# A change to a kernel

A Trainium2 kernel in raw Bass. Each change is traced through the code before it is run; then its result is given, and at the end why.

## The inputs

From the reference program:

~~~python
D_MODEL = 1024
BATCH = 1
SEQ = 1024
DEPTH = 1
CHUNK = 64
Q_BLOCK = 128
DIFF_HEADS = 4
DIFF_DH = 64
DIFF_QK_W = DIFF_HEADS * 2 * DIFF_DH
DIFF_V_W = DIFF_HEADS * 2 * DIFF_DH
GLA_HEADS = 4
GLA_DK = 64
GLA_DV = 128
GLA_QK_W = GLA_HEADS * GLA_DK
GLA_V_W = GLA_HEADS * GLA_DV
GLA_RANK = 16
GLA_GATE_NORM = 16.0
IN_WIDTHS = (DIFF_QK_W, DIFF_QK_W, DIFF_V_W,
             GLA_QK_W, GLA_QK_W, GLA_V_W, GLA_V_W, GLA_RANK,
             D_MODEL, D_MODEL)
IN_WIDTH = sum(IN_WIDTHS)
N_EXPERTS = 32
TOP_K = 4
D_FF = D_MODEL
SWIGLU_LIMIT = 7.0
SWIGLU_ALPHA = 1.702
MOE_BLOCK = 128
N_MOD = 6
EPS = 1e-6
kernel_name = 'hybrid_diffattn_gla_moe_block'
_drawn_inputs = setup_inputs
def setup_inputs(seed: int = 0) -> dict:
    key = jax.random.key(seed)
    ks = jax.random.split(key, 26)
    f32 = jnp.float32
    L, D, E, F = DEPTH, D_MODEL, N_EXPERTS, D_FF
    def nrm(k, shape, scale):
        return jax.random.normal(k, shape, f32) * scale
    return {
        'x': nrm(ks[0], (BATCH, SEQ, D), 1.0),
        'c': nrm(ks[1], (BATCH, D), 1.0),
        'w_ada': nrm(ks[2], (L, D, N_MOD * D), D ** -0.5),
        'b_ada': nrm(ks[3], (L, N_MOD * D), 0.02),
        'norm1_g': 1.0 + nrm(ks[4], (L, D), 0.1),
        'w_in': nrm(ks[5], (L, D, IN_WIDTH), D ** -0.5),
        'lambda_q1': nrm(ks[6], (L, DIFF_DH), 0.1),
        'lambda_k1': nrm(ks[7], (L, DIFF_DH), 0.1),
        'lambda_q2': nrm(ks[8], (L, DIFF_DH), 0.1),
        'lambda_k2': nrm(ks[9], (L, DIFF_DH), 0.1),
        'diff_norm_g': 1.0 + nrm(ks[10], (L, 2 * DIFF_DH), 0.1),
        'w_alpha_up': nrm(ks[11], (L, GLA_RANK, GLA_QK_W), GLA_RANK ** -0.5),
        'b_alpha': nrm(ks[12], (L, GLA_QK_W), 0.1),
        'gla_norm_g': 1.0 + nrm(ks[13], (L, GLA_DV), 0.1),
        'w_branch_diff': nrm(ks[14], (L, DIFF_V_W, D), DIFF_V_W ** -0.5),
        'w_branch_gla': nrm(ks[15], (L, GLA_V_W, D), GLA_V_W ** -0.5),
        'w_out': nrm(ks[16], (L, D, D), D ** -0.5),
        'norm2_g': 1.0 + nrm(ks[17], (L, D), 0.1),
        'w_router': nrm(ks[18], (L, D, E), D ** -0.5),
        'b_router': nrm(ks[19], (L, E), 0.01),
        'w_gate_up': nrm(ks[20], (L, E, D, 2 * F), D ** -0.5),
        'b_gate_up': nrm(ks[21], (L, E, 2 * F), 0.01),
        'w_down': nrm(ks[22], (L, E, F, D), F ** -0.5),
        'b_down': nrm(ks[23], (L, E, D), 0.01),
        'final_norm_g': 1.0 + nrm(ks[24], (D,), 0.1),
    }
def setup_inputs(seed=0):
    import zlib
    import numpy as np
    out = dict(_drawn_inputs(seed))
    spreads = {}
    factors = {'lambda_q1': 125.968,
     'lambda_k2': 142.472,
     'b_gate_up': 8.0,
     'b_down': 8.0,
     'lambda_k1': 5.047}
    for name, (base, spread) in spreads.items():
        noise = np.random.default_rng([zlib.crc32(name.encode()), seed]).standard_normal(out[name].shape)
        drawn = base * np.exp(spread * noise) if base else spread * noise
        out[name] = jnp.asarray(drawn.astype(out[name].dtype))
    for name, factor in factors.items():
        out[name] = (out[name] * factor).astype(out[name].dtype)
    return out
~~~

## The kernel

This version passes the check below. Parts that the changes do not touch are left out, as marked.

~~~python
import math
from contextlib import ExitStack
import concourse.bass as bass
from concourse import mybir
F32 = mybir.dt.float32
F32R = mybir.dt.float32r
I32 = mybir.dt.int32
U32 = mybir.dt.uint32
ALU = mybir.AluOpType
ACT = mybir.ActivationFunctionType
AX = mybir.AxisListType.X
P = 128
D = 1024
SEQ = 1024
KT = D // P
NT = SEQ // P
CHUNK = 64
HEADS = 4
# ... lines 19 to 21 left out
NE = 32
# ... lines 23 to 29 left out
N = 512
# ... lines 31 to 34 left out
LIST = SEQ
NO_ROW = 8191
LIST_WORDS = 3
# ... lines 38 to 46 left out
    def __init__(self, eng, sem, base=0):
        self.eng, self.sem, self.base, self.n = eng, sem, base, 0
# ... lines 49 to 58 left out
def next_offset(nc):
    return -(-nc.sbuf_base // 32) * 32
def three(pe, out, a, w, first, last):
    pe.matmul(out, a[0], w[0], start=first, stop=False)
    pe.matmul(out, a[0], w[1], start=False, stop=False)
    return pe.matmul(out, a[1], w[0], start=False, stop=last)
def phase_modulate(nc, m):
    sem, sb = m.sem, m.scoped
    HALF = KT // 2
# ... lines 68 to 70 left out
    SMALL = C_ROWS + VEC_ROWS + KT + 2
# ... lines 72 to 74 left out
        cols = sb(ctx, "small_columns", [P, SMALL], F32)
# ... lines 76 to 78 left out
        xt = sb(ctx, "xt", [P, NT, D], F32)
# ... lines 80 to 87 left out
        ps = pv[:, 1, P:P + SMALL]
# ... lines 89 to 111 left out
        ahead_in = sem("m_ahead_in")
# ... lines 113 to 295 left out
    sem, sb = m.sem, m.scoped
    with ExitStack() as ctx:
        raw = m.win_raw
        wH = sb(ctx, "win_hi", [P, 2, KT, N], F32R)
        wL = sb(ctx, "win_lo", [P, 2, KT, N], F32R)
# ... lines 301 to 304 left out
        ps = m.psum(ctx, "ps1", [P, 4, N])
        pm = m.psum(ctx, "pm", [P, 2, N])
        g2 = wada[:, 0]
        raw_in = [sem(f"p_raw_in{i}") for i in range(2)]
        hi = sem("p_hi")
        lo = sem("p_lo")
        unit = sem("p_unit")
# ... lines 312 to 451 left out
def phase_attention(nc, m):
    sem, sb = m.sem, m.scoped
    G = 4
    with ExitStack() as ctx:
        raw = sb(ctx, "wg_raw", [P, KT, P], F32)
        wH = sb(ctx, "wg_hi", [P, 2, KT, P], F32R)
        wL = sb(ctx, "wg_lo", [P, 2, KT, P], F32R)
# ... lines 459 to 472 left out
        nrm = sb(ctx, "a_nrm", [P, 3, 2 * NT], F32)
# ... lines 474 to 477 left out
        pS = m.psum(ctx, "paS", [P, 2, SEQ])
        pT = m.psum(ctx, "paT", [P, SEQ])
# ... lines 480 to 482 left out
        on = at[:].rearrange("p (b j n) -> p b j n", b=2, j=G)
# ... lines 484 to 509 left out
        hi = sem("a_hi")
        lo = sem("a_lo")
        gate_in = sem("a_gate_in")
# ... lines 513 to 540 left out
        def _(sp):
# ... lines 542 to 547 left out
            def body(i):
                for b in range(2):
                    sp.wait_ge(pv, U * i + (b + 1) * NT)
                    rows = slice((2 * i + b) * P, (2 * i + b + 1) * P)
                    sp.dma_start(qT[:, b], m.qkT[0, rows, :]).then_inc(head_in[b], 16)
                    sp.dma_start(kT[:, b], m.qkT[1, rows, :]).then_inc(head_in[b], 16)
                    sp.dma_start(vh[:, b], m.by_token[0].rearrange("(t p) n -> p t n", p=P)[:, :, rows]).then_inc(head_in[b], 16)
                    if i == 0 and b == 0:
                        lambdas()
            head_pairs(sp, body)
        @block.gpsimd
        def _(pool):
# ... lines 560 to 571 left out
            for i0 in range(PAIRS):
                for k in range(PAIR_TILES):
# ... lines 574 to 580 left out
                    if k != LOW_RANK:
                        to = m.gatesT.rearrange("a r n -> (a r) n")[g * P:(g + 1) * P, u % 2 * N:(u % 2 + 1) * N]
# ... lines 583 to 586 left out
        def of(b, i):
            return b * NT + i
        @block.tensor
        def _(pe):
# ... lines 591 to 646 left out
            def body(i0):
                seq = [(b, i) for b in range(2) for i in range(NT)]
                for n in range(U + 1):
                    if n < U:
                        score_of(i0, *seq[n])
                    if n in FILLED:
                        gate_part(i0, FILLED.index(n), 0)
                    if n >= 1:
                        turn_of(i0, *seq[n - 1])
                    if n in FILLED:
                        gate_part(i0, FILLED.index(n), 1)
                    if n == U:
                        low_rank(i0)
                    if n >= 1:
                        value_of(i0, *seq[n - 1])
                for part in range(2):
                    gate_part(i0, TAIL[0], part)
                turn_out(i0, 0)
                gate_part(i0, TAIL[1], 0)
                turn_out(i0, 1)
                gate_part(i0, TAIL[1], 1)
                gate_part(i0, TAIL[2], 0)
                turn_out(i0, 2)
                gate_part(i0, TAIL[2], 1)
                turn_out(i0, 3)
            head_pairs(pe, body)
        @block.vector
        def _(dve):
# ... lines 675 to 701 left out
            def body(i0):
# ... lines 703 to 774 left out
        def _(act):
# ... lines 776 to 794 left out
            def body(i0):
# ... lines 796 to 813 left out
                def high_of(g):
                    act.wait_ge(turned_o, U // G * i0 + g + 3)
                    per = NT // G
                    to = m.aTH[:, 2 * i0 + g // per, g % per * G * P:(g % per + 1) * G * P]
# ... lines 818 to 838 left out
                act.activation(nrm[:, 1], nrm[:, 0], ACT.Ln, scale=1.0 / DV, bias=m.eps[:, 0:1]).then_inc(logd, 1)
                act.wait_ge(logd, i0 + 1)
                act.activation(nrm[:, 2], nrm[:, 1], ACT.Exp, scale=-0.5).then_inc(rstd, 1)
# ... lines 842 to 848 left out
            act.sem_inc(sumsq, 1)
            head_pairs(act, body)
def phase_gla(nc, m):
    sem, sb = m.sem, m.scoped
    HALF = NT // 2
    with ExitStack() as ctx:
# ... lines 855 to 862 left out
        allowed = sb(ctx, "g_allowed", [P, 2, P], I32)
# ... lines 864 to 872 left out
        sq = sb(ctx, "g_sq", [P, 2, HEADS, DV], F32)
        sums_of = sb(ctx, "g_sums_of", [P, NT, HEADS], F32)
# ... lines 875 to 882 stand in the diff
        pA = m.psum(ctx, "pA", [P, 2, 4, P])
        pO = m.psum(ctx, "pO", [P, 2, 4, P])
        pS = m.psum(ctx, "pS", [P, 4, P])
# ... lines 886 to 889 left out
        bd_out = sem("g_bd_out")
        once_in = sem("g_once_in")
        ahead_in = sem("g_ahead_in")
# ... lines 893 to 912 left out
        gated = sem("g_gated")
# ... lines 914 to 916 left out
        normed = sem("g_normed")
# ... lines 918 to 924 stand in the diff
            half = pZ[ts.start // HALF][:].rearrange("p a b n -> p (a b n)").rearrange("p (t n) -> p t n", t=HALF)
            return half[:, ts.start % HALF:ts.start % HALF + ts.stop - ts.start]
        pQ = (pT, pG)
        def tiles(eng, step):
            step(0, 0, None, None, True)
            for a in range(1, NT):
                step(a, a % 2, a - 1, 1 - a % 2, a < NT - 1)
            step(None, None, NT - 1, 1, False)
        @block.sync
# ... lines 934 to 947 stand in the diff
            for t in range(2, NT):
# ... lines 949 to 951 left out
                sp.wait_ge(gated, t)
                load_v(t, t % 2)
            sp.wait_ge(bd_out, 16)
        @block.gpsimd
        def _(pool):
# ... lines 957 to 962 left out
            for j in range(2):
                cols = slice(j * CHUNK, (j + 1) * CHUNK)
# ... lines 965 to 971 left out
            c.step(pool.affine_select(out=past[:], in_=past[:], compare_op=ALU.is_gt, fill=0.0, base=0, pattern=[[-1, P]], channel_multiplier=1))
# ... lines 973 to 979 stand in the diff
        @block.tensor
        def _(pe):
            def decays():
                pe.wait_ge(once_in, 16)
                pe.wait_ge(wup_in, 32)
                for t in range(NT):
                    to = pZ[t // HALF][:].rearrange("p a b n -> p (a b n)")[:, (t % HALF) * 256:(t % HALF + 1) * 256]
                    pe.matmul(to, lr[:, t * P:(t + 1) * P], wup[:], start=True, stop=True).then_inc(z_done, 1)
# ... lines 988 to 1005 left out
            def within(t, b):
                pe.wait_ge(v_in[b], 16 * (t - b) + 32)
                pe.wait_ge(masked, 2 * t + 4)
                pe.wait_ge(gated, t + 1)
                for h in range(HEADS):
                    pe.matmul(pO[:, h % 2, h // 2], att[:, b, h % 2, h // 2], gv[:, b, h], start=(h < 2), stop=False, skip_group_check=True)
            def between(t, b, j):
                rows = slice(j * CHUNK, (j + 1) * CHUNK)
                wait_apart(pe, state_done, 2 * (2 * t + j) + 2)
                for h in range(HEADS):
                    r = slice((h % 2) * DH, (h % 2 + 1) * DH)
                    pe.matmul(pO[rows, h % 2, h // 2], qsT[r, b, h // 2, rows], state[r, h // 2], start=False, stop=(h >= 2), skip_group_check=True)
                for h in range(HEADS):
                    r = slice((h % 2) * DH, (h % 2 + 1) * DH)
                    ins = pe.matmul(pS[r, h // 2], qs[rows, b, 2, h * DH:(h + 1) * DH], gv[rows, b, h], start=True, stop=True)
                ins.then_inc(delta, 1)
            def turn_out(t):
                pe.wait_ge(normed, t + 1)
                if t >= 2:
                    pe.wait_ge(lo, t - 1)
# ... lines 1026 to 1032 stand in the diff
                if a is not None:
# ... lines 1034 to 1039 stand in the diff
                    sums(a + 1)
# ... lines 1041 to 1054 stand in the diff
                for j, ts in enumerate(FIRST):
                    act.wait_ge(z_done, ts.stop)
# ... lines 1057 to 1059 left out
                for j, ts in enumerate(FIRST):
# ... lines 1061 to 1071 left out
            def copy_turned(a, b):
                act.wait_ge(turned, a + 1)
                act.activation(qsT[:, b], pT[:], ACT.Copy).then_inc(qsT_done, 1)
# ... lines 1075 to 1078 left out
            def high(t):
                act.wait_ge(turned_o, t + 1)
                act.activation(m.gTH[:, :, t * P:(t + 1) * P], pQ[t % 2][:].rearrange("p a n -> p (a n)").rearrange("p (h n) -> p h n", h=HEADS),
                               ACT.Copy, scale=m.cols[:, 1:2]).then_inc(hi, 1)
            def step(a, ab, t, tb, more):
                if a is not None:
                    copy_turned(a, ab)
                if t is not None:
# ... lines 1087 to 1105 stand in the diff
            dve.memset(state[:], 0.0).then_inc(state_done, 2)
            dve.sem_inc(masked, 2)
            dve.sem_inc(scaled_done, 1)
# ... lines 1109 to 1111 left out
            dve.tensor_tensor(bd3[2 * NE:3 * NE], bd[:], bd3[0:NE].bitcast(F32), ALU.subtract).then_inc(bd_lo, 1)
            def log_alpha(j):
# ... lines 1114 to 1121 stand in the diff
                dve.wait_ge(tile_in[b], 8 * (a - b) + 16)
                dve.wait_ge(exp_done, a + 2)
# ... lines 1124 to 1126 left out
            def mask(a, b):
                wait_apart(dve, scores, a + 1)
                for j in range(2):
                    dve.copy_predicated(att[:, b, j], allowed[:], pA[:, j, 0:2]).then_inc(masked, 1)
            def update(t, b, j):
                dve.wait_ge(delta, 2 * t + j + 1)
                for h2 in range(2):
                    dve.scalar_tensor_tensor(out=state[:, h2], in0=state[:, h2], scalar=dec[:, b, 2 * h2 + j:2 * h2 + j + 1], in1=pS[:, h2],
                                             op0=ALU.mult, op1=ALU.add).then_inc(state_done, 1)
            def gate(t, b):
                dve.wait_ge(squared, t + 1)
                dve.wait_ge(v_in[b], 16 * (t - b) + 32)
                dve.tensor_tensor(kept[:, t].rearrange("p (b a) n -> p a b n", a=2), pO[:, :, 0:2],
                                  gr[:, b].rearrange("p (b a n) -> p a b n", b=2, a=2), ALU.mult).then_inc(gated, 1)
            def sum_squares(t, b):
                dve.reduce_sum(sums_of[:, t], sq[:, b], axis=AX).then_inc(summed, 1)
            def norm(t):
                if t >= 2:
                    dve.wait_ge(turned_o, t - 1)
                dve.tensor_tensor(on[:, t % 2], kept[:, t], root[:, t].unsqueeze(2).to_broadcast([P, HEADS, DV]), ALU.mult).then_inc(normed, 1)
            def low(t):
                dve.wait_ge(hi, t + 1)
                cols = slice(t * P, (t + 1) * P)
                dve.scalar_tensor_tensor(out=m.gTL[:, :, cols],
                                         in0=pQ[t % 2][:].rearrange("p a n -> p (a n)").rearrange("p (h n) -> p h n", h=HEADS), scalar=m.cols[:, 1:2],
                                         in1=m.gTH[:, :, cols].bitcast(F32), op0=ALU.mult, op1=ALU.subtract).then_inc(lo, 1)
# ... lines 1153 to 1158 stand in the diff
                if a is not None:
                    mask(a, ab)
# ... lines 1161 to 1166 stand in the diff
            dve.reciprocal(root[:], root[:]).then_inc(inverse, 1)
            dve.wait_ge(inverse, 1)
# ... lines 1169 to 1171 left out
                    low(t - 1)
            low(NT - 1)
# ... lines 1174 to 1187 stand in the diff
        gate_in = [sem(f"b_gate_in{i}") for i in range(2)]
        whi = sem("b_whi")
        wlo = sem("b_wlo")
        unit = sem("b_unit")
        scaled = sem("b_scaled")
        summed = sem("b_summed")
        hi = sem("b_hi")
        lo = sem("b_lo")
# ... lines 1196 to 1285 stand in the diff
    r.idx = sb(ctx, name + "_idx", [P, 2, 8], U32)
    r.idf = sb(ctx, name + "_idf", [P, 2, 8], F32)
# ... lines 1288 to 1296 left out
    r.ps = m.psum(ctx, name + "_ps", [P, 4, P])
# ... lines 1298 to 1312 left out
def select_experts(dve, v, m, r, t, n):
# ... lines 1314 to 1317 left out
    dve.tensor_scalar(r.sh[:, b], r.top[:, b, 0:TOPK], r.top[:, b, 0:1], None, ALU.subtract).then_inc(r.shifted, 1)
# ... lines 1319 to 1329 left out
        ins = dve.tensor_tensor(m.so_far[:, t], m.so_far[:, t - 1], r.mask[:, b], ALU.add)
    else:
        ins = dve.tensor_copy(m.so_far[:, t], r.mask[:, b])
# ... lines 1333 to 1348 left out
        ins = dve.scalar_tensor_tensor(out=r.wc[:, b], in0=r.hot[:, b, k], scalar=w[:, k:k + 1], in1=r.wc[:, b], op0=ALU.mult, op1=ALU.add)
# ... lines 1350 to 1366 left out
def keep_weights(dve, v, m, r, t, n):
# ... lines 1368 to 1371 left out
    dve.tensor_tensor(low, r.ps[0:NE, 1], high.bitcast(F32), ALU.subtract).then_inc(r.wc_kept, 1)
# ... lines 1373 to 1381 left out
def turn_weights(pe, m, r, t, n):
# ... lines 1383 to 1385 left out
    pe.transpose(r.ps[0:NE, 1], r.wc[:, t % 2], m.ident[:]).then_inc(r.wc_out, 1)
def list_tokens(pool, m, r, t, n):
    b = t % 2
    pool.wait_ge(r.slots, n + 1)
    pool.wait_ge(r.entered, n + 1)
    for k in range(TOPK):
# ... lines 1392 to 1397 stand in the diff
    with ExitStack() as ctx:
        more = sb(ctx, "wo_raw", [P, 4 - OUT_AHEAD, D], F32)
        raw = [m.wo_ahead[:, k] if k < OUT_AHEAD else more[:, k - OUT_AHEAD] for k in range(4)]
        wH = sb(ctx, "wo_hi", [P, KT, D], F32R)
        wL = sb(ctx, "wo_lo", [P, KT, D], F32R)
        xt = sb(ctx, "o_x", [P, 2, D], F32)
        x2 = sb(ctx, "o_x2", [P, 2, D], F32)
        h2 = sb(ctx, "o_h2", [P, 2, D], F32)
        h2T = sb(ctx, "o_h2T", [P, D], F32)
        sq = sb(ctx, "o_sq", [P, D], F32)
        nrm = sb(ctx, "o_nrm", [P, NT, 4], F32)
        wr = sb(ctx, "o_wr", [P, KT, NE], F32)
        br = sb(ctx, "o_br", [P, NE], F32)
        ps = m.psum(ctx, "ps4", [P, 2, D])
        pT = m.psum(ctx, "pT4", [P, D])
        pL = m.psum(ctx, "pL4", [P, N])
        pads = sb(ctx, "o_pads", [P, NE * LIST // P // 2, LIST_WORDS], I32)
        eidi = sb(ctx, "o_eidi", [P, NE], I32)
        r = routing_tiles(m, ctx, "o", pL[:, P:P + NE])
        zero = sb(ctx, "o_zero", [P, D // 4], F32)
        warm = sb(ctx, "o_warm", [P, 1], F32)
        zeros = zero[:].unsqueeze(1).to_broadcast([P, 4, D // 4])
# ... lines 1420 to 1426 left out
        raw_in = [sem(f"o_raw_in{i}") for i in range(4)]
        x_in = [sem(f"o_x_in{i}") for i in range(2)]
        whi = sem("o_whi")
        wlo = sem("o_wlo")
        unit = sem("o_unit")
# ... lines 1432 to 1445 left out
        def _(sp):
            for k in range(KT):
                if k < OUT_AHEAD:
                    sp.sem_inc(raw_in[k], 16)
                    continue
                if k >= 4:
                    sp.wait_ge(wlo, k - 3)
                sp.dma_start(raw[k % 4], m.w_out[0, k * P:(k + 1) * P, :]).then_inc(raw_in[k % 4], 16)
# ... lines 1454 to 1609 left out
    sem, sb = m.sem, m.scoped
# ... lines 1611 to 1787 left out
def phase_experts(nc, m):
    sem, sb = m.sem, m.scoped
    KD = FC // P
    QG = 4
    with ExitStack() as ctx:
# ... lines 1793 to 1842 left out
        TOP, BOTTOM = slice(0, SMALL_BLOCK), slice(SMALL_BLOCK, P)
# ... lines 1844 to 1890 left out
            def body(r, U, two, final=False):
                here = expert_of(sp, r)
                there = None if final else expert_of(sp, r + 1)
                q4 = sp.snap(4 * r)
                for c in range(CH):
                    if final and not two and c == CH - 1:
                        first_sums(r)
                    for half in range(2):
                        wait_apart(sp, gu_lo_done, QG * q4 + QG * (c + 1) + (half + 1) * QG // 2)
                        if c == 0 or not final:
                            gu(here if c == 0 else there, (c + 3) % CH, (c + 1) % 2, half)
                        else:
                            sp.sem_inc(gu_in[(c + 1) % 2][half], 16)
                    wait_apart(sp, dn_lo_done, KD * q4 + KD * (c + 1))
                    if c < 2 or not final:
                        dn(here if c < 2 else there, (c + 2) % CH, c % 2)
                    else:
                        sp.sem_inc(dn_in[c % 2], 16)
                if two and final:
                    first_sums(r)
# ... lines 1911 to 1977 left out
            def body(r, U, two, first):
                B = kept(pool, U // 4)
                if not first:
                    scatter(B, r)
                pool.tensor_copy(dest[:, 0], dest[:, 1]).then_inc(dest_kept, 1)
                if first:
                    wait_apart(pool, gathered[1], 32)
                wait_apart(pool, gathered[0], 16 * r + 32)
                wait_apart(pool, dest_kept, 2 * r + 2)
                pool.tensor_copy(dest[:, 1], rows[:, :, 1:3]).then_inc(dest_kept, 1)
                wait_apart(pool, dest_kept, 2 * r + 3)
                fetch(r + 2)
                wait_apart(pool, pick_used, r + 1)
                choose(r + 1)
                wait_apart(pool, picked, 2 * r + 4)
                wait_apart(pool, rows_in, 32 * r + 96)
                wait_apart(pool, x_turned, 4 * r + 8)
                if two or first:
                    gather(1)
                gather(0)
                if two:
                    scatter_halves(B + 1, 16 if first else pool.snap(16 * r + halves_from))
                if two or first:
                    wait_apart(pool, gathered[1], 16 * r + 48)
# ... lines 2002 to 2053 left out
            def body(r, U, two, first):
                B = kept(pe, U // 4)
                q4 = kept(pe, 4 * r)
                ahead = two or first
                for l, c, s, last, (pc, ps) in units(two):
                    n = U + l
                    if c == 1 and not ahead:
                        pe.sem_inc(x_turned, 2)
                    pe.wait_ge(up_clamped, n + 1)
                    if c == 0 and s == 1:
                        pe.wait_ge(x1_lo_done, r + 1)
                    for k in range(KT):
                        if c == 0 and s == 0 and k % (KT // 2) == 0:
                            pe.wait_ge(x_lo_done, 2 * r + 2 * k // KT + 1)
                        if k == (TURN_A_K if l else 3) and (l or not first):
                            turn_a(n - 1)
                            if c >= 2 and ahead and (s == 0 or two):
                                turn_x(r + 1, 2 * c - (4 if s else 3))
                            if c == 1 and not ahead:
                                turn_x(r + 1, 2)
                        if (s == 1 or not two) and k % 2 == 0:
                            pe.wait_ge(gu_lo_done, QG * q4 + QG * c + k // 2 + 1)
                        if k == KT // 2:
                            if l == 0:
                                pe.wait_ge(picked, 2 * r + 2)
                            to = TOP if s else slice(0, P)
                            for g in range(2):
                                ins = pe.matmul(p_gu[to, l % 2, g], pick[:, g, to], m.bias_hl[:, c * FC:(c + 1) * FC], start=False, stop=False)
                            if (c, s) == (CH - 1, 0):
                                ins.then_inc(pick_used, 1)
                        out, w = p_gu[:, l % 2].rearrange("p g n -> p (g n)"), (gu_hi[:, c % 2, k], gu_lo[:, c % 2, k])
                        if s:
                            ins = both(out, x_both[:, k], w, k == 0, k == KT - 1)
                        else:
                            ins = three(pe, out, (x_hi[:, k], x_lo[:, k]), w, k == 0, k == KT - 1)
                        if c == CH - 1 and last and k == KT // 2 - 1:
                            ins.then_inc(x_half_used, 1)
                    ins.then_inc(hidden, 1)
                    if l or not first:
                        down(n - 1, q4 + (pc if l else -1), B + 2, pc, ps)
                    if first and not two and c in (1, 2):
                        turn_x(r + 1, 2 * c - 2)
                    if c == 2 and not ahead:
                        turn_x(r + 1, 3)
# ... lines 2098 to 2110 left out
        def _(act):
# ... lines 2112 to 2199 left out
            def body(r, U, two, first):
# ... lines 2201 to 2265 left out
        def _(dve):
# ... lines 2267 to 2328 left out
            def body(r, U, two, first):
                if not (two or first):
                    return single(r, U)
                for l, c, s, last, (pc, ps) in units(two):
                    n = U + l
                    if not two:
                        todo = [("g", 0), ("g", 1), ("g", 2), ("g", 3), ("d", 0), ("d", 1)]
                    elif s == 1:
                        todo = [("g", 0), ("d", 0), ("d", 1)]
                    else:
                        todo = [("g", 1), ("g", 2), ("g", 3)]
                    def piece():
                        if todo:
                            kind, j = todo.pop(0)
                            if kind == "d":
                                dn_piece(8 * r + KD * c + j, c, j)
                            else:
                                gu_piece(16 * r + QG * (c + 1) + j, c + 1, j)
                    if l and ps:
                        with_low(n - 1, (l - 1) % 2)
                    piece()
                    if l:
                        activate(n - 1, (l - 1) % 2, ps)
                        piece()
                    if l or not first:
                        low_a(n - 1, ps if l else 0)
                    if (c, s) == ((CH - 1, 0) if two else (CH - 2, 0)):
                        low_x1(r + 1)
                    if (c, s) == (CH - 1, 0):
                        low_x(r + 1, 0)
                        activate(n, l % 2)
                        low_x(r + 1, 1)
                    while todo:
                        piece()
# ... lines 2363 to 2368 left out
    k, sem = Memory(), m.sem
# ... lines 2370 to 2373 left out
        return nc.alloc_sbuf_tensor_at(name, shape, dt, offset=at)
# ... lines 2375 to 2388 left out
    k.to = m.scoped(ctx, "c_to", [P, 1], F32)
    k.nrm = m.scoped(ctx, "c_nrm", [P, NT, 4], F32)
    k.last = ys[:, 0]
    k.junk = junk[:, 0].rearrange("p k n -> p (k n)")
    k.ps = [p_gu[:].rearrange("p b g n -> p (b g n)"), p_dn[:, 1], p_dn[:, 0]]
# ... lines 2394 to 2405 left out
    k.gated = sem("c_gated")
# ... lines 2407 to 2430 left out
        for half in range(2):
# ... lines 2432 to 2435 left out
        for half in range(2):
# ... lines 2437 to 2440 left out
        for half in range(2):
# ... lines 2442 to 2459 left out
    for half in range(2):
        cols = slice(half * N, (half + 1) * N)
# ... lines 2462 to 2468 left out
def combine_vector(dve, m, k, dest):
    weight = dest[:, 1:2].bitcast(F32)
    def gate(t):
# ... lines 2472 to 2474 left out
        cols = slice(half * N, (half + 1) * N)
# ... lines 2476 to 2478 left out
        cols = slice(half * N, (half + 1) * N)
# ... lines 2480 to 2511 left out
def build(nc, x, c, w_ada, b_ada, norm1_g, w_in, lambda_q1, lambda_k1, lambda_q2, lambda_k2, diff_norm_g, w_alpha_up, b_alpha,
          gla_norm_g, w_branch_diff, w_branch_gla, w_out, norm2_g, w_router, b_router, w_gate_up, b_gate_up, w_down, b_down,
          final_norm_g, out):
    with ExitStack() as ctx:
# ... lines 2516 to 2519 left out
        m.w_branch_diff, m.w_branch_gla, m.w_out, m.norm2_g = w_branch_diff, w_branch_gla, w_out, norm2_g
# ... lines 2521 to 2526 left out
        m.gatesT = dram("gates_transposed", [4, N, SEQ])
# ... lines 2528 to 2535 left out
        def sem(name):
            phase_sems.append(nc.alloc_semaphore(name))
            return phase_sems[-1]
# ... lines 2539 to 2542 left out
        m.sem = sem
        m.scoped = lambda c, name, shape, dt: c.enter_context(nc.sbuf_tensor(name, shape, dt))
        m.psum = lambda c, name, shape: c.enter_context(nc.psum_tensor(name, shape, F32))
        sb = lambda name, shape, dt: m.scoped(ctx, name, shape, dt)
# ... lines 2547 to 2549 left out
        m.cols = sb("norm_cols", [P, 2], F32)
# ... lines 2551 to 2556 left out
        with ExitStack() as merged:
            with ExitStack() as scope:
                with ExitStack() as normed:
                    m.hTH = m.scoped(normed, "hT_hi", [P, KT, SEQ], F32R)
                    m.hTL = m.scoped(normed, "hT_lo", [P, KT, SEQ], F32R)
                    with ExitStack() as first:
                        m.win_raw = m.scoped(first, "win_raw", [P, 2, KT, N], F32)
# ... lines 2564 to 2567 left out
                    scope.enter_context(nc.sbuf_tensor("right_pad", [P, 24], F32, side="right"))
                    m.aTH = scope.enter_context(nc.sbuf_tensor("aT_hi", [P, HEADS, SEQ], F32R, side="right"))
                    m.aTL = scope.enter_context(nc.sbuf_tensor("aT_lo", [P, HEADS, SEQ], F32R, side="right"))
                    phase_attention(nc, m)
                    end_phase()
                m.gTH = scope.enter_context(nc.sbuf_tensor("gT_hi", [P, HEADS, SEQ], F32R, side="right"))
                m.gTL = scope.enter_context(nc.sbuf_tensor("gT_lo", [P, HEADS, SEQ], F32R, side="right"))
                ahead = ExitStack()
                m.wb_raw = ahead.enter_context(nc.sbuf_tensor("wb_raw", [P, 2, 2, HEADS, P], F32, side="right"))
# ... lines 2577 to 2585 stand in the diff
            def right(name, shape, dt):
                return routing.enter_context(nc.sbuf_tensor(name, shape, dt, side="right"))
            m.logits = right("logits", [P, NT, NE], F32)
            m.entry = right("list_entries", [P, TOPK, NT, LIST_WORDS], I32)
# ... lines 2590 to 2598 left out
        with ExitStack() as raw:
            m.raw_at = next_offset(nc)
# ... lines 2601 to 2646 left out
~~~

## The check

Each version is built for the chip and then run in the instruction-level simulator with its race detector on. The run must end, and the outputs must be finite and agree with the reference within bounds. A version can fail by a data race, a semaphore race, a deadlock, NaN or inf, wrong values, a read of memory that it has not written, or a refusal by the build. The simulator fills memory that was never written with NaN and refuses most reads of bytes that still belong to an earlier tile. The race detector takes semaphore waits and drains, with what follows from them, as order. Queue order serves between TensorE's matmuls and transposes, except in the row-tile case below; on another engine it does not order a compute instruction's write after an earlier compute instruction's read, whatever the distance. It also counts as data races, when nothing orders them, two engines on one PSUM bank and 32-partition quadrant, reads included; two matmuls from different row tiles of one tiling mode into one bank and quadrant; and two Pool instructions in which different Q7 cores both read or both write the same 16 partitions, the cores being counted from each operand's start partition. A wait on an engine's compute instruction covers its earlier compute instructions. Most reads of SBUF or PSUM bytes last written under another tensor's name are refused, padding included.

## Change 1, to the kernel above

~~~diff
--- before.py
+++ after.py
@@ -875,8 +875,13 @@
         root = sb(ctx, "g_root", [P, NT, HEADS], F32)
         kept = sb(ctx, "g_kept", [P, NT, HEADS, DV], F32)
         on = sb(ctx, "g_on", [P, 2, HEADS, DV], F32)
+        m.early_at = next_offset(nc)
         bd = sb(ctx, "g_bd", [NE, D], F32)
         bd3 = sb(ctx, "g_bd3", [3 * NE, D], F32R)
+        early_rest = sb(ctx, "g_early_rest", [P, EARLY // 2, SEQ], F32)
+        m.early = nc.alloc_sbuf_tensor_at("g_early", [P, EARLY, SEQ], F32, offset=m.early_at)
+        aH = sb(ctx, "g_wa_hi", [P, 3, HEADS, P], F32R)
+        aL = sb(ctx, "g_wa_lo", [P, 3, HEADS, P], F32R)
         pG = m.psum(ctx, "pG", [P, 2, 256])
         pz = m.psum(ctx, "pz", [P, N])
         pT = m.psum(ctx, "pT", [P, 4, P])
@@ -918,7 +923,22 @@
         turned_o = sem("g_turned_o")
         hi = sem("g_hi")
         lo = sem("g_lo")
+        wa_in = sem("g_wa_in")
+        wa_hi = sem("g_wa_hi")
+        wa_lo = sem("g_wa_lo")
+        early_done = sem("g_early_done")
+        early_kept = sem("g_early_kept")
+        late_kept = sem("g_late_kept")
         block = ctx.enter_context(nc.Block())
+        HEAD_UNITS = ((2, 0), (2, 1), (3, 0))
+        TAIL_UNITS = ((3, 1), (0, 0), (0, 1), (1, 0), (1, 1))
+        WEIGHTS_OF = (2, 3, 0, 1)
+        PLACE = {2: 0, 3: 1, 0: 2, 1: 0}
+        pE = (pT[:].rearrange("p a n -> p (a n)"), pS[:].rearrange("p a n -> p (a n)"), pA[:, 0].rearrange("p a n -> p (a n)"))
+        def late_bank(n):
+            return pA[:, n % 2].rearrange("p a n -> p (a n)")
+        def early_to(q, half):
+            return m.early[:, q, half * N:(half + 1) * N]
         pZ = (pA, pO)
         FIRST = (slice(0, 2), slice(2, 4), slice(4, 8))
         def z_of(ts):
@@ -934,14 +954,19 @@
         def _(sp):
             sp.dma_start(lr[:], m.lrT[:, :]).then_inc(once_in, 16)
             sp.dma_start(bd[:], m.b_down[0]).then_inc(bd_in, 16)
+            def load_first(q):
+                sp.dma_start(m.wb_raw[:, q % 2, 0], m.w_branch_diff[0].rearrange("(k p) n -> p k n", p=P)[:, :, q * P:(q + 1) * P]).then_inc(wa_in, 16)
             def load(t, b):
                 sp.dma_start(qk[:, b].rearrange("p a n -> p (a n)"), m.by_token[1, t * P:(t + 1) * P, :]).then_inc(tile_in[b], 16)
             def load_v(t, b):
                 rows = slice(t * P, (t + 1) * P)
                 sp.dma_start(gv[:, b].rearrange("p h n -> p (h n)"), m.by_token[2, rows, :]).then_inc(v_in[b], 16)
                 sp.dma_start(gr[:, b], m.by_token[3, rows, :]).then_inc(v_in[b], 16)
+            load_first(2)
             for b in range(2):
                 load(b, b)
+                if b == 0:
+                    load_first(3)
                 load_v(b, b)
             sp.wait_ge(bd_lo, 1)
             sp.dma_start(m.bias_parts, bd3[:].bitcast(F32)).then_inc(bd_out, 16)
@@ -973,7 +998,7 @@
             for j in range(2):
                 c.inc(pool.tensor_copy(allowed[:, j], allowf[:]))
             m.g_consts = c.n
-            pool.wait_ge(gated, 2)
+            pool.wait_ge(wa_lo, 2)
             for q in range(2):
                 load_branches(m, pool, q, slice(q * P, (q + 1) * P), ahead_in)
             pool.wait_ge(ahead_in, 64)
@@ -1026,7 +1051,20 @@
                 for h in range(HEADS):
                     ins = pe.transpose(pQ[t % 2][:].rearrange("p a n -> p (a n)")[:, h * P:(h + 1) * P], on[:, t % 2, h], m.ident[:])
                 ins.then_inc(turned_o, 1)
+            def branch(q, half, to):
+                cols = slice(half * N, (half + 1) * N)
+                pe.wait_ge(wa_lo, WEIGHTS_OF.index(q) + 1)
+                for k in range(HEADS):
+                    w = (aH[:, PLACE[q], k], aL[:, PLACE[q], k])
+                    ins = three(pe, to, w, (m.aTH[:, k, cols], m.aTL[:, k, cols]), k == 0, k == HEADS - 1)
+                ins.then_inc(early_done, 1)
+            def late_branch(n):
+                if n >= 2:
+                    pe.wait_ge(late_kept, n - 1)
+                branch(*TAIL_UNITS[n], late_bank(n))
             def step(a, ab, t, tb, more):
+                if a == 0:
+                    pe.wait_ge(early_kept, 2)
                 if t is not None:
                     within(t, tb)
                     between(t, tb, 0)
@@ -1034,6 +1072,8 @@
                     turn(a, ab)
                 if t is not None:
                     between(t, tb, 1)
+                if a == 0:
+                    pe.wait_ge(early_kept, 3)
                 if a is not None:
                     score(a, ab)
                 if more:
@@ -1041,14 +1081,21 @@
             pe.sem_inc(gated, 1)
             pe.sem_inc(exp_done, 1)
             decays()
+            for n in range(2):
+                branch(*HEAD_UNITS[n], pE[n])
             pe.wait_ge(consts, m.g_consts)
             pe.wait_ge(la_done, 1)
             sums(0)
             pe.wait_ge(la_done, 3)
+            branch(*HEAD_UNITS[2], pE[2])
             tiles(pe, step)
             pe.wait_ge(exp_done, NT + 1)
+            late_branch(0)
+            late_branch(1)
             for t in range(NT):
                 turn_out(t)
+                if t in (1, 3, 5):
+                    late_branch(2 + t // 2)
         @block.scalar
         def _(act):
             def softplus():
@@ -1087,19 +1134,40 @@
                     squares(t, tb)
                 if more:
                     decay_exps(a + 1, 1 - ab, t is not None)
+                if t in (4, 5):
+                    first_high(t - 2)
             act.dma_start(wup[0:RANK], m.w_alpha_up[0]).then_inc(wup_in, 16)
             act.dma_start(wup[RANK:RANK + 1], m.b_alpha).then_inc(wup_in, 16)
             act.sem_inc(summed, 2)
             act.wait_ge(bd_gated, 1)
             for j in range(2):
                 act.activation(bd3[j * NE:(j + 1) * NE], bd[:], ACT.Copy).then_inc(bd_hi, 1)
+            def first_high(n):
+                q = WEIGHTS_OF[n]
+                if n < 2:
+                    act.wait_ge(wa_in, 16 * (n + 1))
+                else:
+                    act.wait_ge(ahead_in, 64)
+                if q == 1:
+                    act.wait_ge(early_kept, 2)
+                act.activation(aH[:, PLACE[q]], m.wb_raw[:, q % 2, 0], ACT.Copy).then_inc(wa_hi, 1)
+            def late_keep(n):
+                act.wait_ge(early_done, len(HEAD_UNITS) + n + 1)
+                act.activation(early_to(*TAIL_UNITS[n]), late_bank(n), ACT.Copy).then_inc(late_kept, 1)
+            first_high(0)
             softplus()
+            first_high(1)
             decay_exps(0, 0, False)
             tiles(act, step)
+            act.wait_ge(bd_out, 16)
+            late_keep(0)
             act.wait_ge(summed, NT + 2)
             act.activation(root[:], sums_of[:], ACT.Sqrt, scale=1.0 / DV, bias=m.eps[:, 0:1]).then_inc(rooted, 1)
+            late_keep(1)
             for t in range(NT):
                 high(t)
+                if t in (2, 4, 6):
+                    late_keep(1 + t // 2)
         @block.vector
         def _(dve):
             dve.memset(att[:], 0.0).then_inc(att_set, 1)
@@ -1114,8 +1182,19 @@
                 ts = FIRST[j]
                 dve.wait_ge(soft_done, j + 1)
                 dve.scalar_tensor_tensor(out=la[:, ts], in0=z_of(ts), scalar=0.0, in1=za[:, ts], op0=ALU.min, op1=ALU.subtract).then_inc(la_done, 1)
+            def first_low(n):
+                q = WEIGHTS_OF[n]
+                dve.wait_ge(wa_hi, n + 1)
+                dve.tensor_tensor(aL[:, PLACE[q]], m.wb_raw[:, q % 2, 0], aH[:, PLACE[q]].bitcast(F32), ALU.subtract).then_inc(wa_lo, 1)
+            def early_keep(n):
+                dve.wait_ge(early_done, n + 1)
+                dve.tensor_copy(early_to(*HEAD_UNITS[n]), pE[n]).then_inc(early_kept, 1)
+            first_low(0)
             for j in range(len(FIRST)):
                 log_alpha(j)
+            first_low(1)
+            for n in range(2):
+                early_keep(n)
             dve.wait_ge(consts, m.g_consts)
             dve.wait_ge(att_set, 1)
             def scale(a, b):
@@ -1153,6 +1232,8 @@
             def step(a, ab, t, tb, more):
                 if a is not None:
                     scale(a, ab)
+                if a == 0:
+                    early_keep(2)
                 if t is not None:
                     update(t, tb, 0)
                     update(t, tb, 1)
@@ -1161,6 +1242,8 @@
                 if t is not None:
                     gate(t, tb)
                     sum_squares(t, tb)
+                if t in (4, 5):
+                    first_low(t - 2)
             tiles(dve, step)
             dve.wait_ge(gated, NT + 1)
             dve.wait_ge(rooted, 1)
@@ -1174,14 +1257,16 @@
 def load_branches(m, eng, b, cols, done):
     for j, w in enumerate((m.w_branch_diff, m.w_branch_gla)):
         eng.dma_start(m.wb_raw[:, b, j], w[0].rearrange("(k p) n -> p k n", p=P)[:, :, cols]).then_inc(done, 16)
-def phase_merge(nc, m):
+def phase_merge(nc, m, merged):
     sem, sb = m.sem, m.scoped
     with ExitStack() as ctx:
         raw = m.wb_raw
+        m.mTL = nc.alloc_sbuf_tensor_at("mergedT_lo", [P, KT, SEQ], F32R, offset=m.early_at - EARLY * SEQ * 4)
         wH = sb(ctx, "wb_hi", [P, 2, 2 * HEADS, P], F32R)
         wL = sb(ctx, "wb_lo", [P, 2, 2 * HEADS, P], F32R)
+        tmp = sb(ctx, "merge_tmp", [P, 2, N], F32)
+        sb(ctx, "merge_gap", [P, (m.early_at + EARLY * SEQ * 4 - next_offset(nc)) // 4], F32)
         gate = sb(ctx, "gate_in", [P, 2, 2, SEQ], F32)
-        tmp = sb(ctx, "merge_tmp", [P, 2, N], F32)
         mg = sb(ctx, "merge_out", [P, 2, N], F32)
         ps = m.psum(ctx, "ps3", [P, 2, 2, N])
         raw_in = [sem(f"b_raw_in{i}") for i in range(2)]
@@ -1196,90 +1281,90 @@
         gate_on = sem("b_gate_on")
         out_ahead = sem("b_out_ahead")
         block = ctx.enter_context(nc.Block())
-        def tiles(eng, body):
-            with eng.Fori(0, KT // 2) as i:
-                for b in range(2):
-                    body(2 * i + b, b)
-        def tiles_ahead(eng, weights, rest):
+        def branches_of(q):
+            return (1,) if q < EARLY else (0, 1)
+        def tiles_ahead(weights, rest):
             weights(0, 0)
-            with eng.Fori(0, KT // 2 - 1) as i:
-                for b in range(2):
-                    weights(2 * i + b + 1, 1 - b)
-                    rest(2 * i + b, b)
-            weights(KT - 1, 1)
-            rest(KT - 2, 0)
-            rest(KT - 1, 1)
+            for q in range(KT):
+                if q + 1 < KT:
+                    weights(q + 1, 1 - q % 2)
+                rest(q, q % 2)
         @block.sync
         def _(sp):
-            sp.sem_inc(wlo, 2)
             sp.sem_inc(lo, 4)
-            for b in range(2):
-                sp.sem_inc(raw_in[b], 32)
             def gates(q, b):
                 sp.wait_ge(lo, 2 * q + 2)
                 for j in range(2):
-                    sp.dma_start(gate[:, b, j], m.gatesT.rearrange("(j a) r n -> j (a r) n", j=2)[j, bass.ds(q * P, P), :]).then_inc(gate_in[b], 16)
+                    sp.dma_start(gate[:, b, j], m.gatesT.rearrange("(j a) r n -> j (a r) n", j=2)[j, q * P:(q + 1) * P, :]).then_inc(gate_in[b], 16)
             gates(0, 0)
             gates(1, 1)
             for k in range(OUT_AHEAD):
                 sp.dma_start(m.wo_ahead[:, k], m.w_out[0, k * P:(k + 1) * P, :]).then_inc(out_ahead, 16)
-            with sp.Fori(0, KT // 2 - 1) as i:
-                for b in range(2):
-                    q = 2 * i + b
-                    sp.wait_ge(wlo, q + 3)
-                    load_branches(m, sp, b, bass.ds((q + 2) * P, P), raw_in[b])
-                    gates(q + 2, b)
+            for q in range(2, KT):
+                b = q % 2
+                sp.wait_ge(wlo, q - 1)
+                for j in branches_of(q):
+                    w = (m.w_branch_diff, m.w_branch_gla)[j]
+                    sp.dma_start(raw[:, b, j], w[0].rearrange("(k p) n -> p k n", p=P)[:, :, q * P:(q + 1) * P]).then_inc(raw_in[b], 16)
+                gates(q, b)
             sp.wait_ge(out_ahead, 16 * OUT_AHEAD)
+        def loaded(q):
+            return 16 * sum(len(branches_of(j)) for j in range(2, q + 1) if j % 2 == q % 2)
         @block.scalar
         def _(act):
-            act.sem_inc(unit, 4)
             def weights(q, b):
-                act.wait_ge(raw_in[b], 16 * (q - b) + 32)
-                act.wait_ge(unit, 2 * q + 2)
-                act.activation(wH[:, b].rearrange("p k n -> p (k n)"), raw[:, b].rearrange("p j k n -> p (j k n)"), ACT.Copy).then_inc(whi, 1)
+                if q >= 2:
+                    act.wait_ge(raw_in[b], loaded(q))
+                    act.wait_ge(unit, 2 * q - 2)
+                js = slice(branches_of(q)[0], 2)
+                ks = slice(HEADS * branches_of(q)[0], 2 * HEADS)
+                act.activation(wH[:, b, ks].rearrange("p k n -> p (k n)"), raw[:, b, js].rearrange("p j k n -> p (j k n)"), ACT.Copy).then_inc(whi, 1)
             def rest(q, b):
                 act.wait_ge(gate_in[b], 16 * (q - b) + 32)
                 act.activation(gate[:, b], gate[:, b], ACT.Sigmoid).then_inc(gate_on, 1)
                 for half in range(2):
                     u = 2 * q + half
                     act.wait_ge(summed, u + 1)
-                    act.activation(m.mTH[:, bass.ds(q, 1), half * N:(half + 1) * N].rearrange("p a n -> p (a n)"), mg[:, half], ACT.Copy).then_inc(hi, 1)
-            tiles_ahead(act, weights, rest)
+                    act.activation(m.mTH[:, q, half * N:(half + 1) * N], mg[:, half], ACT.Copy).then_inc(hi, 1)
+            tiles_ahead(weights, rest)
         @block.vector
         def _(dve):
             def weights(q, b):
                 dve.wait_ge(whi, q + 1)
-                dve.tensor_tensor(wL[:, b].rearrange("p k n -> p (k n)"), raw[:, b].rearrange("p j k n -> p (j k n)"),
-                                  wH[:, b].bitcast(F32).rearrange("p k n -> p (k n)"), ALU.subtract).then_inc(wlo, 1)
+                js = slice(branches_of(q)[0], 2)
+                ks = slice(HEADS * branches_of(q)[0], 2 * HEADS)
+                dve.tensor_tensor(wL[:, b, ks].rearrange("p k n -> p (k n)"), raw[:, b, js].rearrange("p j k n -> p (j k n)"),
+                                  wH[:, b, ks].bitcast(F32).rearrange("p k n -> p (k n)"), ALU.subtract).then_inc(wlo, 1)
             def rest(q, b):
                 dve.wait_ge(gate_on, q + 1)
                 for half in range(2):
                     u = 2 * q + half
                     cols = slice(half * N, (half + 1) * N)
-                    dve.wait_ge(unit, u + 5)
+                    dve.wait_ge(unit, u + 1)
                     for j in range(2):
-                        dve.tensor_tensor(tmp[:, j], ps[:, half, j], gate[:, b, j, cols], ALU.mult).then_inc(scaled, 1)
+                        of = ps[:, half, j] if j in branches_of(q) else m.early[:, q, cols]
+                        dve.tensor_tensor(tmp[:, j], of, gate[:, b, j, cols], ALU.mult).then_inc(scaled, 1)
                     dve.wait_ge(scaled, 2 * u + 6)
                     dve.tensor_tensor(mg[:, half], tmp[:, 0], tmp[:, 1], ALU.add).then_inc(summed, 1)
                     dve.wait_ge(hi, u + 1)
-                    to = (slice(None), bass.ds(q, 1), cols)
-                    dve.tensor_tensor(m.mTL[to].rearrange("p a n -> p (a n)"), mg[:, half], m.mTH[to].bitcast(F32).rearrange("p a n -> p (a n)"), ALU.subtract).then_inc(lo, 1)
-            tiles_ahead(dve, weights, rest)
+                    dve.tensor_tensor(m.mTL[:, q, cols], mg[:, half], m.mTH[:, q, cols].bitcast(F32), ALU.subtract).then_inc(lo, 1)
+            tiles_ahead(weights, rest)
         @block.tensor
         def _(pe):
             pe.sem_inc(scaled, 4)
-            def body(q, b):
-                pe.wait_ge(wlo, q + 3)
+            for q in range(KT):
+                b = q % 2
+                pe.wait_ge(wlo, q + 1)
                 for half in range(2):
                     u = 2 * q + half
                     pe.wait_ge(scaled, 2 * u + 2)
                     cols = slice(half * N, (half + 1) * N)
-                    for j, (oH, oL) in enumerate(((m.aTH, m.aTL), (m.gTH, m.gTL))):
+                    for j in branches_of(q):
+                        oH, oL = ((m.aTH, m.aTL), (m.gTH, m.gTL))[j]
                         for k in range(HEADS):
                             kk = j * HEADS + k
                             ins = three(pe, ps[:, half, j], (wH[:, b, kk], wL[:, b, kk]), (oH[:, k, cols], oL[:, k, cols]), k == 0, k == HEADS - 1)
                     ins.then_inc(unit, 1)
-            tiles(pe, body)
 def routing_tiles(m, ctx, name, rank_ps=None):
     r, sb, sem = Memory(), m.scoped, m.sem
     r.top = sb(ctx, name + "_top", [P, 2, 8], F32)
@@ -1392,6 +1477,7 @@
         pool.indirect_dma_start(out=m.lists[:, :], out_offset=bass.IndirectOffsetOnAxis(ap=r.slotu[:, b, k:k + 1], axis=0),
                                 in_=m.entry[:, k, t, :], in_offset=None).then_inc(r.listed[b], 16)
 OUT_AHEAD = 2
+EARLY = KT // 2
 RANK_K, TURN_H_K, LOGIT_K = 1, 4, 7
 def phase_out(nc, m):
     sem, sb = m.sem, m.scoped
@@ -2577,9 +2663,8 @@
                 phase_gla(nc, m)
                 end_phase()
                 m.mTH = m.scoped(merged, "mergedT_hi", [P, KT, SEQ], F32R)
-                m.mTL = m.scoped(merged, "mergedT_lo", [P, KT, SEQ], F32R)
                 m.wo_ahead = m.scoped(merged, "wo_ahead", [P, OUT_AHEAD, D], F32)
-                phase_merge(nc, m)
+                phase_merge(nc, m, merged)
                 end_phase()
                 ahead.close()
             routing = ExitStack()
~~~

### Trace

1. The hunks, in order.
- GLA allocations: `m.early_at` is taken before `bd`, `bd3` and `early_rest`. `m.early` is laid over them, and `aH` and `aL` are added.
- Semaphores `wa_in`, `wa_hi`, `wa_lo`, `early_done`, `early_kept`, `late_kept`; the unit lists; `pE` over pT, pS and pA bank 0; `late_bank` over pA.
- SP: `load_first(2)` and `load_first(3)` into `wb_raw`.
- Pool: the `load_branches` wait moves from `gated` to `wa_lo`.
- PE: three head branches and five late branches.
- ACT: `first_high`, `late_keep`. DVE: `first_low`, `early_keep`.
- Merge: `m.mTL` placed at a fixed offset, `tmp` moved, `merge_gap` added, loops unrolled, and only the GLA branch computed for q < 4.
- `EARLY = 4`.
- build: the scoped `mergedT_lo` is removed, and `merged` is passed to `phase_merge`.

2. Overlay sizes. `bd` and `bd3` take 4096 bytes each per partition and `early_rest` takes 2·1024·4 = 8192, so 16384 in all. `m.early` is 4·1024·4 = 16384. Head units write q = 2 and 3, which is `early_rest`. Does (0,0) overwrite `bd` too early? ACT has `act.wait_ge(bd_out, 16)` before `late_keep(0)`. That DMA reads `bd3` after `bd_lo`, and the subtract that raises `bd_lo` reads `bd`. The late units start after that, so this is ordered.

3. Head PSUM. Units 0 and 1 use pT and pS. PE waits `early_kept` 2 before the first `turn`, and 3 before `score(0)`. Unit 2 takes pA bank 0, which held z; `pe.wait_ge(la_done, 3)` precedes it, after the last `log_alpha` has read z. Could `early_keep(2)` block `scale(0)`? It stands after it, and PE has already issued unit 2 behind `wa_lo` 2, which DVE raises in `first_low(1)` after `log_alpha`. No cycle.

4. Weights. Pool reloads `wb_raw` at `wa_lo` 2, when both first tiles have been split by DVE. `wa_hi` precedes `wa_lo`, so the ACT reads are covered as well. n = 2 (q = 0) goes to place 2, which is fresh. n = 3 (q = 1) reuses place 0 after `early_kept` 2, by when the q = 2 matmuls are finished. `first_low(3)` waits `wa_hi` 4 and inherits that order.

5. Late units. The last `within` waits `masked` 18, so the DVE reads of pA are over before `late_branch(0)`. `late_branch(2)`, (3) and (4) follow `turn_out` 1, 3 and 5 and wait `late_kept` 1, 2 and 3. ACT gives 1 and 2 before its `high` loop and 3 after `high(2)`. `high(2)` needs `turned_o` 3, and nothing PE does before that waits on `late_kept` above 1. `late_keep(3)` needs `early_done` 7, from the branch after `turn_out(3)`. The last, after `high(6)`, needs 8, from the branch after `turn_out(5)`. It runs through.

6. Merge counts. `loaded`: q = 2 gives 16, q = 4 gives 48, q = 6 gives 80. SP issues q = 4 only after `wlo` 3, when q = 2 was consumed. ACT rewrites `wH` at `unit` 2q-2, which covers tile q-2. PE waits `scaled` 2u+2, which with the 4 preset means u-1 has been read. DVE takes `m.early[:, q, cols]` for q < 4, under the name that wrote it. These close.

7. Inside merge, `mTL` starts at `early_at - 16384` and is 32768 bytes, so `mTL[:, 4:8]` lies exactly on `m.early`. q = 4 overwrites early[0], which was read at q = 0; the read increments `scaled` and DVE waits on `scaled` before adding. So the write is ordered after that read.
   `merge_gap` reaches to `early_at + 16384`, keeping `gate` and `mg` above. For `wL` and `tmp` to stay below `mTL`, its start must be at least 60 KiB above the merge base (mTH 32, wo_ahead 8, wH 8, wL 8, tmp 4). The earlier GLA allocations are left out, so that sum cannot be formed.

8. Who keeps `mTL` after merge? It was `m.mTL = m.scoped(merged, "mergedT_lo", ...)`, living on the `merged` stack. Now it is `nc.alloc_sbuf_tensor_at(...)` on a bare offset, and the parameter `merged` is used nowhere in `phase_merge`. The only thing that covers those bytes is `sb(ctx, "merge_gap", ...)`, whose `ctx` closes at the end of the phase. Does the fixed allocation itself move the stack? `early_rest` and `merge_gap` exist to reserve space around such tensors, and the gap size `early_at + 16384 - next_offset(nc)` is formed after `mTL` is placed. If `mTL` had moved the base, the gap would start past its own end. So it reserves nothing.

9. What does `phase_out` allocate there? After mTH and wo_ahead (40 KiB) come `more` at 40 to 48, `wo_hi` at 48 to 80, `wo_lo` at 80 to 112, then xt, x2 and h2 up to 136, then h2T and sq, in KiB above the same base.
   During GLA the right side holds aTH, aTL, gTH and gTL (64 KiB) and wb_raw (16 KiB). The Trainium skill puts usable SBUF at about 208 KiB per partition, so the left side ends near 128 KiB, `aH` and `aL` (12 KiB) included. So `early_at + 16` is at most about 116 and `mTL` starts at most near 84. With the lower bound of step 7, `mTL` lies over `wo_hi` or `wo_lo`.

10. Consequence. `phase_out` splits all of `w_out` into these two tensors, both holding all KT rows at once. The matmul lines are left out, but `mTL` is the low half of the merged operand of the output projection, for which `wL` and `wH` are prepared. By the second token tile every row of `wo_hi` and `wo_lo` has been written, so reads of `mTL` meet bytes last written under another name. That is refused on any schedule. For the first tile, PE's read of `mTL` row 0 and ACT's or DVE's write of a later weight row may also be unordered, since the weights had no reason to wait on those reads. Which of the two shows first depends on lines left out.

11. Weighing. GLA and merge close on the printed waits. The lost reservation of `mTL` in `phase_out` is the fault. The refused read follows on every schedule, while a race on the same bytes is possible in the first tile. The forecast is a read of bytes that now belong to another tensor, with a data race as the alternative.

Verdict before the run: it reads memory that it has not written, or goes out of bounds (chance of passing: 10 in 100).

### Result

The version failed with a semaphore race.

~~~text
SemaphoreRace: Activation (I-5790) waits for semaphore $138 g_wa_in >= 16, which can be met by SP (I-5167) (incremented it to 16) and also by SP (I-5169) (incremented it to 32): on hardware the wait may pass after either.
~~~

## Trying a fix

The message says that the Activation wait for `g_wa_in` at 16 can be met by either of two SP DMAs. They are `load_first(2)` and `load_first(3)`, both printed with `then_inc(wa_in, 16)`. Only `load(0, 0)` is issued between them, and no wait. ACT's `first_high(0)` waits for 16, but the second DMA is ordered neither after that wait nor after the first completion, so its increments may fill the count before `wb_raw[:, 0, 0]` has landed. Each of the two loads needs its own semaphore: that keeps both in flight, where a wait between them would hold SP back. The printed merge loads into `raw` wait on `wlo` and need no such change. Steps 8 to 10 also found `mTL` unreserved in `phase_out`; the patch places the tensors there around it.

~~~diff
--- before.py
+++ after.py
@@ -924,5 +924,5 @@
         hi = sem("g_hi")
         lo = sem("g_lo")
-        wa_in = sem("g_wa_in")
+        wa_in = [sem(f"g_wa_in{i}") for i in range(2)]
         wa_hi = sem("g_wa_hi")
         wa_lo = sem("g_wa_lo")
@@ -956,5 +956,5 @@
             sp.dma_start(bd[:], m.b_down[0]).then_inc(bd_in, 16)
             def load_first(q):
-                sp.dma_start(m.wb_raw[:, q % 2, 0], m.w_branch_diff[0].rearrange("(k p) n -> p k n", p=P)[:, :, q * P:(q + 1) * P]).then_inc(wa_in, 16)
+                sp.dma_start(m.wb_raw[:, q % 2, 0], m.w_branch_diff[0].rearrange("(k p) n -> p k n", p=P)[:, :, q * P:(q + 1) * P]).then_inc(wa_in[q % 2], 16)
             def load(t, b):
                 sp.dma_start(qk[:, b].rearrange("p a n -> p (a n)"), m.by_token[1, t * P:(t + 1) * P, :]).then_inc(tile_in[b], 16)
@@ -1146,5 +1146,5 @@
                 q = WEIGHTS_OF[n]
                 if n < 2:
-                    act.wait_ge(wa_in, 16 * (n + 1))
+                    act.wait_ge(wa_in[q % 2], 16)
                 else:
                     act.wait_ge(ahead_in, 64)
@@ -1485,10 +1485,11 @@
         more = sb(ctx, "wo_raw", [P, 4 - OUT_AHEAD, D], F32)
         raw = [m.wo_ahead[:, k] if k < OUT_AHEAD else more[:, k - OUT_AHEAD] for k in range(4)]
+        xt = sb(ctx, "o_x", [P, 2, D], F32)
+        h2T = sb(ctx, "o_h2T", [P, D], F32)
+        sb(ctx, "out_gap", [P, (m.early_at + EARLY * SEQ * 4 - next_offset(nc)) // 4], F32)
         wH = sb(ctx, "wo_hi", [P, KT, D], F32R)
         wL = sb(ctx, "wo_lo", [P, KT, D], F32R)
-        xt = sb(ctx, "o_x", [P, 2, D], F32)
         x2 = sb(ctx, "o_x2", [P, 2, D], F32)
         h2 = sb(ctx, "o_h2", [P, 2, D], F32)
-        h2T = sb(ctx, "o_h2T", [P, D], F32)
         sq = sb(ctx, "o_sq", [P, D], F32)
         nrm = sb(ctx, "o_nrm", [P, NT, 4], F32)
~~~

Each `wa_in` semaphore now gets a single DMA and one wait for its full 16. In `phase_out`, `more`, `xt` and `h2T` take 20 KiB, the same as `wH`, `wL` and `tmp` below `mTL` in merge, and `out_gap` covers `mTL`. About 90 KiB then follow `m.early`'s end, which merge's fit bounds near 108 KiB. The main risks are the space total with left-out allocations, one more semaphore, and a fault that the early stop hid. Chance of passing: 70 in 100.

The patched version was refused by the build.

~~~text
AssertionError: ran out of SBUF while allocating tensor o_at (dt.float32[128, 4, 32]); need 512B, have 384B (base=225344, top=225728)
  line 2682, in build: phase_out(nc, m)
  line 1503, in phase_out: r = routing_tiles(m, ctx, "o", pL[:, P:P + NE])
  line 1378, in routing_tiles: r.at = sb(ctx, name + "_at", [P, TOPK, NE], F32)
  line 2631, in <lambda>: m.scoped = lambda c, name, shape, dt: c.enter_context(nc.sbuf_tensor(name, shape, dt))
~~~

### A second try, on top of the first

The first try says nothing yet about `wa_in`: its `out_gap` made the build refuse `phase_out` before the simulator ran. The left stack stands at 225344 and the right side at 225728, so 384 bytes are left where `o_at` needs 512; later routing tiles and `zero` (1024) must follow. The patch filled only 20480 bytes below `mTL`, and whatever room remained there was lost under `out_gap`. The version with `mergedT_lo` on the stack fitted, so the same tensors fit again if that room is filled. Its size rests on left-out allocations, so it has to be taken from `next_offset(nc)` against the start of `mTL`. Each of `o_x2`, `o_h2`, `o_sq`, `o_pads`, `o_wr`, `o_zero` and three small tiles goes below where it fits, and above otherwise.

~~~diff
--- before.py
+++ after.py
@@ -1487,20 +1487,33 @@
         xt = sb(ctx, "o_x", [P, 2, D], F32)
         h2T = sb(ctx, "o_h2T", [P, D], F32)
+        room = m.early_at - EARLY * SEQ * 4 - next_offset(nc)
+        wanted = {
+            "o_x2": ([P, 2, D], F32),
+            "o_h2": ([P, 2, D], F32),
+            "o_sq": ([P, D], F32),
+            "o_pads": ([P, NE * LIST // P // 2, LIST_WORDS], I32),
+            "o_wr": ([P, KT, NE], F32),
+            "o_zero": ([P, D // 4], F32),
+            "o_nrm": ([P, NT, 4], F32),
+            "o_br": ([P, NE], F32),
+            "o_eidi": ([P, NE], I32),
+        }
+        placed = {}
+        for name, (shape, dt) in wanted.items():
+            size = 4 * math.prod(shape[1:])
+            if size <= room:
+                placed[name] = sb(ctx, name, shape, dt)
+                room -= size
         sb(ctx, "out_gap", [P, (m.early_at + EARLY * SEQ * 4 - next_offset(nc)) // 4], F32)
         wH = sb(ctx, "wo_hi", [P, KT, D], F32R)
         wL = sb(ctx, "wo_lo", [P, KT, D], F32R)
-        x2 = sb(ctx, "o_x2", [P, 2, D], F32)
-        h2 = sb(ctx, "o_h2", [P, 2, D], F32)
-        sq = sb(ctx, "o_sq", [P, D], F32)
-        nrm = sb(ctx, "o_nrm", [P, NT, 4], F32)
-        wr = sb(ctx, "o_wr", [P, KT, NE], F32)
-        br = sb(ctx, "o_br", [P, NE], F32)
+        for name, (shape, dt) in wanted.items():
+            if name not in placed:
+                placed[name] = sb(ctx, name, shape, dt)
+        x2, h2, sq, pads, wr, zero, nrm, br, eidi = [placed[name] for name in wanted]
         ps = m.psum(ctx, "ps4", [P, 2, D])
         pT = m.psum(ctx, "pT4", [P, D])
         pL = m.psum(ctx, "pL4", [P, N])
-        pads = sb(ctx, "o_pads", [P, NE * LIST // P // 2, LIST_WORDS], I32)
-        eidi = sb(ctx, "o_eidi", [P, NE], I32)
         r = routing_tiles(m, ctx, "o", pL[:, P:P + NE])
-        zero = sb(ctx, "o_zero", [P, D // 4], F32)
         warm = sb(ctx, "o_warm", [P, 1], F32)
         zeros = zero[:].unsqueeze(1).to_broadcast([P, 4, D // 4])
~~~

The room below `mTL` now holds as many whole tiles as the sizes allow, so `wo_hi` and all above it start at the same place but with less behind them. What cannot be filled must not exceed the space the stacked layout left free, and left-out lines decide that. `mTL` stays covered, and each `wa_in` semaphore serves one DMA. A total still too large, or a fault behind the first race, remains the main risk. Chance of passing: 66 in 100.

The patched version passed the check.

The run confirms both patches together on the check; the patched version was not run on a chip. Splitting `wa_in` cures the semaphore race. No run showed the unreserved `mTL` alone, so `out_gap` and the placement are not proven separately. They add no wait.

The first forecast's "near 108 KiB" is false: it used 80 KiB on the right, where `wb_raw` is 8192 bytes. The second's "all above it" is false as well: `wo_lo` starts at the same place, but the tiles placed below `out_gap` no longer stand above it, and what followed them starts elsewhere.

## Why change 1 failed

The Trainium skill's DMA page decides the case: the engines of one DMA finish independently, each adding 1, so a partial total over two DMAs may mix both. It asks for one semaphore per in-flight slot. Before the change `phase_gla` loaded `wb_raw` only under `ahead_in`, waited for at 64, the total of its four DMAs.

A chip could be harmed too (not run): ACT could copy part of `m.wb_raw[:, 0, 0]` before it lands, and `first_low(0)` waits only on `wa_hi`.

The trace in hindsight. Step 4 stopped short. It followed `wa_hi`, `wa_lo` and the Pool reload but never quoted `act.wait_ge(wa_in, 16 * (n + 1))` or counted `wa_in`, which step 1 had listed. So step 11's claim that GLA closes on its printed waits is false. The slots of `tile_in[b]`, `v_in[b]` and `raw_in[b]` each have their own semaphore.

Step 9 counts `wb_raw` as 16 KiB; 2·2·4·128·4 is 8192 bytes. Its ceiling of 84 KiB is therefore too low. The refused layout gives a better one: the printed tensors between `out_gap` and `routing_tiles` take 88960 bytes, so `mTL` starts at most at 225344 - 88960 - 32768 = 103616, about 101 KiB. That is below the 112 KiB where `wo_lo` ended, so `mTL` still met `wo_hi` or `wo_lo`, and the conclusion holds.

Step 6 misreads one count. `scaled` starts at 4 and gains 2 per unit, so a wait for 2u+2 means that unit u-2 has been read, not u-1. That is enough, because `ps[:, half, j]` is reused every second unit.

The second fault that steps 8 to 10 reason out, the unreserved `mTL` in `phase_out`, was never shown by a run: the semaphore race was reported first, and both patches covered `mTL`. In the patched version `out_gap` pushes `wH` and `wL` above `early_at + EARLY * SEQ * 4`.

To carry over. When a change adds DMA loads that share a semaphore, list the increments that can be in flight at each wait: a threshold below their total does not show which load has landed. Give each slot its own semaphore, wait for the total, or issue the later load only after the wait for the earlier one.
